# A change to a kernel

A Trainium2 kernel in Tile. Each change is traced through the code before it is run; then its result is given, and at the end why.

## The inputs

From the reference program:

~~~python
D_MODEL = 1024
BATCH = 1
SEQ = 256
DEPTH = 2
GRID_W = 64
CTX_LEN = 256
N_EVEN = (DEPTH + 1) // 2
N_ODD = DEPTH // 2
MLA_HEADS = 8
QK_NOPE_DIM = 64
QK_ROPE_DIM = 32
QK_HEAD_DIM = QK_NOPE_DIM + QK_ROPE_DIM
V_HEAD_DIM = 64
Q_LORA_RANK = 384
KV_LORA_RANK = 256
QK_SCALE = QK_HEAD_DIM ** -0.5
ROPE_BASE = 10000.0
BLOCK_Q = 128
CONV_GROUPS = 8
CONV_GROUP_DIM = 64
CONV_DIM = CONV_GROUPS * CONV_GROUP_DIM
CONV_WIDTH = 3
CONV_OFFSET = Q_LORA_RANK + KV_LORA_RANK + QK_ROPE_DIM
IN_PROJ_DIM = CONV_OFFSET + 3 * CONV_DIM
MIX_OUT_DIM = MLA_HEADS * V_HEAD_DIM + CONV_DIM
FOURIER_GROUPS = 4
FOURIER_GROUP_DIM = D_MODEL // FOURIER_GROUPS
D_FF = ((8 * D_MODEL + 3 * 256 - 1) // (3 * 256)) * 256
EPS = 1e-6
DEPTH_2 = 1
MIX_WIDTH = D_MODEL
HEAD_DIM = 64
ATTN_WIDTH = MIX_WIDTH // 2
N_Q_HEADS = ATTN_WIDTH // HEAD_DIM
N_KV_HEADS = 2
KV_GROUP = N_Q_HEADS // N_KV_HEADS
KV_WIDTH = N_KV_HEADS * HEAD_DIM
WINDOW = 128
ATTN_BLOCK = 128
LRU_BLOCKS = 8
LRU_C = 8.0
def setup_inputs(seed=0):
    out = dict(first_inputs(seed))
    for name, value in second_inputs(seed + 1).items():
        if name != "x":
            out[name + "_2"] = value
    return out
def setup_inputs(seed=0):
    import zlib
    import numpy as np
    out = dict(_drawn_inputs(seed))
    spreads = {}
    factors = {'ctx': 2.976,
     'norm2_g': 2.867,
     'q_norm_g': 8.0,
     'kv_norm_g': 8.0,
     'q_gain': 8.0,
     'k_gain': 8.0,
     'g_mix_2': 3.084,
     'conv_b_2': 16.395,
     'b_rg_a_2': 64.0,
     'b_rg_x_2': 63.091,
     'sinks_2': 64.0,
     'g_attn_out_2': 25.178,
     'g_lru_out_2': 26.847,
     'b_router_2': 44.168,
     'b_gu_2': 60.262,
     'b_down_2': 64.0,
     'b_ada_2': 2.77,
     'g_ffn_2': 8.0}
    for name, (base, spread) in spreads.items():
        noise = np.random.default_rng([zlib.crc32(name.encode()), seed]).standard_normal(out[name].shape)
        drawn = base * np.exp(spread * noise) if base else spread * noise
        out[name] = __import__('jax').numpy.asarray(drawn.astype(out[name].dtype))
    for name, factor in factors.items():
        out[name] = (out[name] * factor).astype(out[name].dtype)
    return out
~~~

## The kernel

This version passes the check below. Parts that the changes do not touch are left out, as marked.

~~~python
from contextlib import ExitStack
import concourse.bass as bass
import concourse.tile as tile
from concourse import mybir
from concourse.bass import ds
from concourse.masks import make_identity
from concourse._compat import with_exitstack
F32 = mybir.dt.float32
F32R = mybir.dt.float32r
BF16 = mybir.dt.bfloat16
I32 = mybir.dt.int32
AF = mybir.ActivationFunctionType
ALU = mybir.AluOpType
AX = mybir.AxisListType
PSUM = bass.MemoryType.PSUM
EPS = 1e-6
D = 1024
T = 256
NK = D // 128
NF = 22
NE = 32
CAPS = [128, 96, 128] + [96] * 5 + [64] * 10 + [32] * 14
BLOCKS = ([[0], [1, 31], [8, 9], [18, 19], [10, 11], [2]] + [[3 + j, 30 - j] for j in range(5)]
          + [[12 + 2 * j, 13 + 2 * j] for j in range(3)] + [[20 + 2 * j, 21 + 2 * j] for j in range(3)])
PIECES = [(0, 512), (512, 256), (768, 256)]
QSCALE = 96 ** -0.5
BIG = 3e38
C_U = 0
# ... lines 29 to 33 left out
C_ROUTE = 353
# ... lines 35 to 67 left out
def kernel_body(ctx: ExitStack, tc: tile.TileContext, I, cst_in, att_in, dft_in, out, dbg=None):
# ... lines 69 to 71 left out
    V = nc.vector
    mm = nc.tensor.matmul
    const = ctx.enter_context(tc.tile_pool(name="const", bufs=1))
# ... lines 75 to 82 left out
    ps_acc, ps_mm, ps_aux = Banks(0, 1, 2, 3), Banks(4, 5), Banks(6, 7)
    ident = const.tile([128, 128], F32, name="ident")
    make_identity(nc, ident)
    cst = const.tile([128, C_ROUTE], F32, name="cst")
# ... lines 87 to 90 left out
    class Ring:
# ... lines 92 to 103 left out
        def add(self, load, units=()):
# ... lines 105 to 128 left out
        def done(self, i):
            self.finished.add(i)
            self.fill()
        def ahead(self):
            while self.u_split < min(len(self.units), self.u_used + self.la, self.hold):
# ... lines 134 to 136 left out
                src = view(self.tiles[i])
# ... lines 138 to 177 left out
    def u_cols(n, c0, w=128, base=0):
# ... lines 179 to 200 left out
    def add_ffn(layer, between=None):
        w1, w3, w2 = I["ffn_w1"][layer], I["ffn_w3"][layer], I["ffn_w2"][layer]
        for f0 in range(0, NF, 4):
            n = min(4, NF - f0)
            c0 = f0 * 128
# ... lines 206 to 255 left out
    ring.add(spec_cols(w_in2, 0, 512), [u_q(i) for i in range(4)])
# ... lines 257 to 265 left out
    ring.add(spec_rows(w_out2, 4, 4), [u_rows(D, j) for j in range(4)])
    ring.add(load_wattn, [u_rows(D, j) for j in range(4)])
    w_gu, w_dn = I["w_gu_2"][0], I["w_down_2"][0]
    def expert(e, by_cols=False):
        gu = w_gu[ds(e, 1)].rearrange("o (q k p) n -> q p (o k) n", k=2, p=128)
# ... lines 271 to 304 left out
    mods = {k: const.tile([128, 48], F32, name=f"mod{k}") for k in (0, 1, 2, "c")}
# ... lines 306 to 308 left out
    pc = p1.enter_context(tc.tile_pool(name="pc", bufs=1))
    att = pc.tile([128, C_ATT], F32, name="att")
    vt0 = pc.tile([128, 128], F32, name="vt0")
    cT = pc.tile([128, NK, 32], F32, name="cT")
    c2T = pc.tile([128, NK, 32], F32, name="c2T")
    qkg = pc.tile([128, 2, 96], F32, name="qkg")
    gcol = pc.tile([96, 2], F32, name="gcol")
    sinkb = pc.tile([128, 8], F32, name="sinkb")
# ... lines 317 to 324 left out
        mm(ps, w[0], x[0], start=start, stop=False)
        mm(ps, w[0], x[1], start=False, stop=False)
        mm(ps, w[1], x[0], start=False, stop=stop)
    def by_k(unit, width=128, nk=NK):
        return [u[:, :nk * width].rearrange("p (k n) -> p k n", k=nk) for u in unit]
    def gemm(ps, unit, x, nk=NK, width=128):
# ... lines 331 to 333 left out
    def gemm3(pss, units, x):
        ws = [by_k(u) for u in units]
        for j, ks in ((0, (0, 1)), (1, (0, 1)), (0, (2, 3, 4)), (1, (2, 3, 4)), (2, (0, 1, 2, 3, 4)), (0, (5, 6, 7)), (1, (5, 6, 7)),
                      (2, (5, 6, 7))):
            for k in ks:
                mm3(pss[j], (ws[j][0][:, k], ws[j][1][:, k]), (x[0][:, k], x[1][:, k]), k == 0, k == NK - 1)
    class Stats:
        def __init__(self, bank, n, width):
            self.ps = bank("ssq")
            self.n, self.scale = n, float(width) ** -0.5
            self.sqs, self.i = [], 0
        def sq(self, src):
            t = wk.tile([128, T], F32, tag="sq", name="sq", bufs=4)
            act(t, src, AF.Square, scale=self.scale)
            self.sqs.append([t[:, 128 * a:128 * a + 128] for a in range(2)])
        def mm(self, most=NK):
            for _ in range(min(most, len(self.sqs) - self.i)):
                for a in range(2):
                    mm(self.ps[:, a:a + 1], self.sqs[self.i][a], ones[:, 0:1],
                       start=(self.i == a == 0), stop=(self.i == self.n - 1 and a == 1))
                self.i += 1
        def rsqrt(self):
            self.r = wk.tile([128, 2], F32, tag="r2", name="r2", bufs=2)
            act(self.r, self.ps[:, :2], AF.Sqrt, bias=eps)
            V.reciprocal(self.r, self.r)
        def spread(self):
            for a in range(2):
                mm(self.ps[:, 256 + 128 * a:384 + 128 * a], self.r[:, a:a + 1].to_broadcast([128, 128]), ident, start=True, stop=True)
            return self.ps[:, 256:]
    def stats(src, n, width, bank):
        st = Stats(bank, n, width)
        for k in range(n):
            st.sq(src(k))
# ... lines 367 to 371 left out
    def affine(g, mod, c0):
        A = wk.tile([128, NK], F32, tag="affA", name="affA", bufs=2)
        V.scalar_tensor_tensor(A, mod[:, c0 + 8:c0 + 16], 1.0, g, op0=ALU.add, op1=ALU.mult)
        return A, mod[:, c0:c0 + 8]
    def split(hi, lo, src):
        act(hi, src, AF.Identity)
        V.tensor_tensor(lo, src, hi.bitcast(F32), ALU.subtract)
    def modulate(src, rs, A, B, dst, between=None):
        fs = []
        for k in range(NK + 1):
            if between and k in between:
                between[k]()
            if k < NK:
                f = wk.tile([128, T], F32, tag="nt", name="nt", bufs=3)
                V.scalar_tensor_tensor(f, src[:, k], A[:, k:k + 1], rs, op0=ALU.mult, op1=ALU.mult)
                act(dst[0][:, k], f, AF.Identity, bias=B[:, k:k + 1])
# ... lines 388 to 391 left out
    def norm_in(st, step, A, B, dst, between=None):
# ... lines 393 to 401 left out
        modulate(xT, rs, A, B, dst, between)
    class Ada:
        def __init__(self, key, g, bank):
            self.key, self.g, self.bank = key, g, bank
            self.stat = c2T if key == 2 else cT
            bias = (vt0[:, 0:48], vt0[:, 48:96], vt1[:, 0:48])[key]
            self.outs = [(0, mods[key], bias)] + ([(1, mods["c"], bias)] if (key, g) == (0, 0) else [])
        def step(self, q):
            rid = ada_specs[self.key, self.g][q]
            assert rid < ring.loaded
# ... lines 412 to 414 left out
            for kk in range(2):
                k = 2 * q + kk
                for c in range(4):
                    mm(self.ps[32 * c:32 * c + 32, :], self.stat[:, k], raw[:, kk, 512 * c:512 * c + 512],
                       start=(k == 0), stop=(k == NK - 1))
            ring.done(rid)
        def evac(self):
            self.ev = wk.tile([128, 512], F32, tag="adaev", name="adaev", bufs=1)
            act(self.ev, self.ps, AF.Identity)
        def finish(self, bank=None):
# ... lines 425 to 428 left out
            for j in range(4):
                nc.tensor.transpose(pt[:, 128 * j:128 * j + 128], self.ev[:, 128 * j:128 * j + 128], ident)
            pv = pt.rearrange("p (j q c) -> p q j c", j=4, q=4)
            for c, mod, bias in self.outs:
                V.tensor_tensor(mod[:, 16 * g:16 * g + 16].rearrange("p (q j) -> p q j", q=4), pv[:, :, :, c],
                                bias[:, 16 * g:16 * g + 16].rearrange("p (q j) -> p q j", q=4), ALU.add)
    mr = ExitStack()
    mxr = mr.enter_context(tc.tile_pool(name="mxr", bufs=1, side="right"))
# ... lines 437 to 440 left out
    xt = t8([128, 2, D], F32, "xt")
    nc.sync.dma_start(xt, I["x"][0].rearrange("(a p) d -> p a d", p=128))
    vc = mx.tile([24, 128], F32, tag="qs", bufs=2, name="vc")
    for j, nm in enumerate(("c", "c_ctx", "c_2")):
        a = I[nm]
# ... lines 446 to 448 left out
    ct = t8([128, 2, D], F32, "ct")
    v0 = mx.tile([128, 128], F32, tag="qs", bufs=2, name="v0")
    nc.gpsimd.dma_start(v0[0:96, :], I["ada_b"].rearrange("l (a b) -> (l a) b", b=128))
    nc.gpsimd.dma_start(v0[96:112, :], I["norm1_g"].rearrange("l (a b) -> (l a) b", b=128))
    nc.gpsimd.dma_start(v0[112:128, :], I["norm2_g"].rearrange("l (a b) -> (l a) b", b=128))
# ... lines 454 to 458 left out
    nc.gpsimd.dma_start(v1[r0:r0 + 4, :].rearrange("p (h b) -> p h b", h=2),
                        I["g_attn_out_2"][0].rearrange("(h a b) -> a h b", h=2, b=64))
    NV1 = r0 + 4
    def row(ap, n):
        return bass.AP(tensor=ap.tensor, offset=ap.offset, ap=[[0, 128], [1, n]])
    nc.gpsimd.dma_start(qkg[:, 0], row(I["q_gain"], 96))
    nc.gpsimd.dma_start(qkg[:, 1], row(I["k_gain"], 96))
    nc.gpsimd.dma_start(sinkb, row(I["sinks_2"], 8))
    V.memset(gcol, 1.0)
    for j, nm in enumerate(("q_gain", "k_gain")):
        nc.gpsimd.dma_start(gcol[0:64, j:j + 1], I[nm][0, 0:64].rearrange("(a b) -> a b", b=1))
    V.memset(cT, 0.0)
    V.memset(c2T, 0.0)
    pv = ps_aux("pvc")
    nc.tensor.transpose(pv[:, :24], vc, ident[:24, :24])
    pvr = pv[:, :24].rearrange("p (j k) -> p k j", j=3)
    act(cT[:, :, 0:2], pvr[:, :, 0:2], AF.Silu)
    act(c2T[:, :, 0:1], pvr[:, :, 2:3], AF.Identity)
    def vcol(key, n):
        return vt1[:, VT1[key]:VT1[key] + n]
    def to_feature(src, dst):
        pb = Banks(6, 7)
        for j in range(4):
            ps = pb("tr")
            for k2 in range(2):
                for a in range(2):
                    nc.tensor.transpose(ps[:, 256 * k2 + 128 * a:256 * k2 + 128 * a + 128],
                                        src[:, a, (2 * j + k2) * 128:(2 * j + k2 + 1) * 128], ident)
# ... lines 487 to 489 left out
    st = stats(lambda k: xT[:, k], NK, D, Banks(4))
    for q in range(3):
        ada.step(q)
        if q == 0:
            rs = st.spread()
            nc.sync.dma_start(ct, I["ctx"][0].rearrange("(a p) d -> p a d", p=128))
    pv = Banks(6)("pv0")
    nc.tensor.transpose(pv[:, :128], v0, ident)
# ... lines 498 to 502 left out
    A, B = affine(vt0[:, 96:104], mods[0], 0)
# ... lines 504 to 519 left out
    st = stats(lambda k: cxT[:, k], NK, D, Banks(7))
    pv = Banks(6)("pv1")
    nc.tensor.transpose(pv[:, :NV1], v1[:NV1, :], ident[:NV1, :NV1])
    V.tensor_copy(vt1[:, :NV1], pv[:, :NV1])
    A, B = affine(vt0[:, 96:104], mods["c"], 0)
    ring.la = 2
    ring.ahead()
    for j in range(3):
        act(sqq[:, j], pss[j], AF.Square, scale=384 ** -0.5)
# ... lines 529 to 535 left out
    def conv_c(j):
        ps = pg("cvc")
        gemm(ps[:, :T], ring.take(), h)
        act(cc[:, j], ps[:, :T], AF.Identity)
# ... lines 540 to 542 left out
    for j in range(2):
        u = ring.take()
        ps = pg("ckv")
        gemm(ps[:, :T], u, h)
        gemm(ps[:, T:], u, hc)
        act(sqk[:, j], ps, AF.Square, scale=256 ** -0.5)
        act(ckg[:, j], ps, AF.Identity, scale=vcol("kvng", 2)[:, j:j + 1])
    u = ring.take()
    ps = pg("kpe")
    gemm(ps[:32, :T], u, h, width=32)
    gemm(ps[:32, T:], u, hc, width=32)
    act(kpT, ps[:32], AF.Identity)
    sT = (mxr.tile([128, 4, T], F32R, name="sThi"), mxr.tile([128, 4, T], F32R, name="sTlo"))
    aT = (mxr.tile([128, 4, T], F32R, name="aThi"), mxr.tile([128, 4, T], F32R, name="aTlo"))
    def conv_u(j):
        ps = pg("cvu")
        gemm(ps[:, :T], ring.take(), h)
        def rest():
            zz = mx.tile([128, T + 2], F32, tag="zz", bufs=2, name="zz")
            V.memset(zz[:, 0:1], 0.0)
            V.memset(zz[:, T + 1:T + 2], 0.0)
            V.tensor_tensor(zz[:, 1:T + 1], ps[:, :T], cc[:, j], ALU.mult)
            cw = vcol("cw", 12).rearrange("p (w a) -> p w a", w=3)
            V.tensor_scalar(cc[:, j], zz[:, 0:T], cw[:, 0, j:j + 1], None, op0=ALU.mult)
            for w in (1, 2):
                V.scalar_tensor_tensor(cc[:, j], zz[:, w:w + T], cw[:, w, j:j + 1], cc[:, j], op0=ALU.mult, op1=ALU.add)
        later.append(rest)
    def conv_b(j):
        ps = pg("cvb")
        gemm(ps[:, :T], ring.take(), h)
        def rest():
            V.tensor_tensor(cc[:, j], ps[:, :T], cc[:, j], ALU.mult)
            split(sT[0][:, j], sT[1][:, j], cc[:, j])
        later.append(rest)
# ... lines 577 to 579 left out
    ps = ps_aux("ssq6")
# ... lines 581 to 586 left out
    act(r6, ps[:, :6], AF.Sqrt, bias=eps)
    V.reciprocal(r6, r6)
    kpe = mx.tile([128, 4, 32], F32, name="kpe")
    ps = ps_aux("kpet")
    for a in range(4):
        nc.tensor.transpose(ps[:, 32 * a:32 * a + 32], kpT[:, 128 * a:128 * a + 128], ident[:32, :32])
# ... lines 593 to 595 left out
    def rope(dst, src, a, nh):
        s = src.rearrange("p h (r x d) -> p h r x d", r=2, x=2)
        d = dst.rearrange("p h (r x d) -> p h r x d", r=2, x=2)
        c = cs(C_COS, a)[:, None].to_broadcast([128, nh, 2, 8])
        sn = cs(C_SIN, a)[:, None].to_broadcast([128, nh, 2, 8])
# ... lines 601 to 613 left out
    def heads_to_T(src, dst, gc, a):
        for hh in range(2):
            ps = ps_aux("hT")
            for j in range(4):
                nc.tensor.transpose(ps[:96, 128 * j:128 * j + 128], src[:, 4 * hh + j], ident)
            d = dst[0][:, 4 * hh:4 * hh + 4] if len(dst) == 1 else dst[hh]
            act(d[:, :, 128 * a:128 * a + 128], ps[:96].rearrange("p (j t) -> p j t", j=4), AF.Identity, scale=gc)
    raw_uq = ring.tiles[r_uq][:, :2304].rearrange("p (k n) -> p k n", k=3)
    raw_ukv = ring.tiles[r_ukv][:, :2048].rearrange("p (k n) -> p k n", k=2)
    def q_part(a):
        qs = mx.tile([128, 8, 96], F32, tag="qs", name="qs", bufs=2)
        for hh in range(2):
# ... lines 626 to 629 left out
            act(qs[:, 4 * hh:4 * hh + 4], ps[:, :384].rearrange("p (j d) -> p j d", j=4), AF.Identity,
                scale=r6[:, a:a + 1])
# ... lines 632 to 634 left out
        V.tensor_reduce(ms, tmp, axis=AX.X, op=ALU.add)
        act(ms, ms, AF.Sqrt, bias=eps, scale=1.0 / 96)
        V.reciprocal(ms, ms)
        V.tensor_tensor(qs, qs, ms[:, :, None].to_broadcast([128, 8, 96]), ALU.mult)
        V.tensor_tensor(tmp[:, :, 64:96], qs[:, :, 64:96], qkg[:, 0, 64:96][:, None].to_broadcast([128, 8, 32]), ALU.mult)
        rope(qs[:, :, 64:96], tmp[:, :, 64:96], a, 8)
        return lambda: heads_to_T(qs, qT, gcol[:, 0:1], a)
    def k_part(a):
        kn = mx.tile([128, 8, 64], F32, tag="kn", bufs=1, name="kn")
        for hh in range(2):
# ... lines 645 to 649 left out
            act(kn[:, 4 * hh:4 * hh + 4], pr[:, :, 0:64], AF.Identity, scale=r6[:, 2 + a:3 + a])
            act(vv[:, a, 4 * hh:4 * hh + 4], pr[:, :, 64:128], AF.Identity, scale=r6[:, 2 + a:3 + a])
# ... lines 652 to 658 left out
        V.tensor_scalar(ms, ms, sp1, None, op0=ALU.add)
        act(ms, ms, AF.Sqrt, bias=eps, scale=1.0 / 96)
        V.reciprocal(ms, ms)
        V.tensor_tensor(kf[:, :, 0:64], kn, ms[:, :, None].to_broadcast([128, 8, 64]), ALU.mult)
# ... lines 663 to 669 left out
        V.tensor_tensor(kf[:, :, 64:96], kr.to_broadcast([128, 8, 32]), ms[:, :, None].to_broadcast([128, 8, 32]), ALU.mult)
# ... lines 671 to 674 left out
    ring.done(r_uq)
# ... lines 676 to 688 left out
    ring.done(r_ukv)
# ... lines 690 to 715 left out
    def soft_exp(i):
        if i < len(steps):
# ... lines 718 to 722 left out
            act(p, ps, AF.Exp, bias=m1[:, 0:1], scale=QSCALE, accum_out=m1[:, 1:2])
# ... lines 724 to 728 left out
    for i, (hd, a) in enumerate(steps):
# ... lines 730 to 739 left out
        pp = ps_aux("pT")
        for j in range(4):
            nc.tensor.transpose(pp[:, 128 * j:128 * j + 128], p[:, 128 * j:128 * j + 128], ident)
        act(pT[hd][:, :, 128 * a:128 * a + 128], pp.rearrange("p (j t) -> p j t", j=4), AF.Identity)
        if a == 1 and hd % 2 == 1:
# ... lines 745 to 749 left out
            def rest(pav=pav, n=hd // 2):
                act(aT[0][:, n], pav[:, :T], AF.Identity)
                V.tensor_tensor(aT[1][:, n], pav[:, :T], aT[0][:, n].bitcast(F32), ALU.subtract)
            later.append(rest)
# ... lines 754 to 762 left out
    def out_proj(xa, xb, gate, st):
        pr = Banks(4, 5)
        order = [4, 5, 6, 7, 0, 1, 2, 3]
        for n in range(NK):
# ... lines 767 to 769 left out
            for i, k in enumerate(order):
# ... lines 771 to 775 left out
    st = Stats(Banks(7), NK, D)
    out_proj(aT, sT, mods[0][:, 16:24], st)
# ... lines 778 to 785 left out
    rq = ctx.enter_context(tc.tile_pool(name="rq", bufs=1, side="right"))
    bias = rq.tile([96, 3 * D], BF16, name="bias")
# ... lines 788 to 792 left out
    def ffn(mod, gain, st, gap, mid=None, extra=()):
# ... lines 794 to 797 left out
        accs = [ps_acc(f"w2_{j}") for j in range(4)]
        pr = Banks(4, 5)
        nst = Stats(Banks(7), NK, D)
# ... lines 801 to 814 left out
        for f in range(NF):
            if f == 0:
                u1, u3 = ring.take(2)
                p1_, p3_ = pr("h1")[:, :T], pr("h3")[:, :T]
                ws = [by_k(u) for u in (u1, u3)]
                for k in range(NK + 4):
                    for j, ps in enumerate((p1_, p3_)):
                        i = k - 4 * j
                        if 0 <= i < NK:
                            mm3(ps, (ws[j][0][:, i], ws[j][1][:, i]), (h[0][:, i], h[1][:, i]), i == 0, i == NK - 1)
# ... lines 825 to 852 left out
    st = ffn(mods[0], vt0[:, 112:120], st, Ada(1, 0, Banks(6)), Ada(1, 2, Banks(6)))
# ... lines 854 to 857 left out
    A, B = affine(vt0[:, 104:112], mods[1], 0)
    norm_in(st, gap.step, A, B, h)
    s3 = ExitStack()
    yp = s3.enter_context(tc.tile_pool(name="yp", bufs=1))
# ... lines 862 to 865 left out
    def dft_features(g):
        Y = (yp.tile([128, 2, 512], F32R, tag="Yhi", name="Yhi", bufs=2), yp.tile([128, 2, 512], F32R, tag="Ylo", name="Ylo", bufs=2))
        for a in range(2):
            ps = p_y("y1")
            for k in range(2):
                sl = slice(128 * a, 128 * a + 128)
                mm3(ps, (h[0][:, 2 * g + k, sl], h[1][:, 2 * g + k, sl]), (tw[0][:, k], tw[1][:, k]), k == 0, k == 1)
            for s, sg in ((0, 1.0), (1, -1.0)):
                sl = slice(256 * s, 256 * s + 256)
                act(Y[0][:, a, sl], ps[:, sl], AF.Identity, scale=sg)
                V.scalar_tensor_tensor(Y[1][:, a, sl], ps[:, sl], sg, Y[0][:, a, sl].bitcast(F32), op0=ALU.mult, op1=ALU.subtract)
        Ys[g] = Y
    def dft_tokens(g):
        Y = Ys.pop(g)
        for lh in range(2):
            ps = p_z("y2")[:, :T]
            n = 0
            for a in range(2):
                for s in range(2):
                    c0 = 256 * s + 128 * lh
                    mm3(ps, (Y[0][:, a, c0:c0 + 128], Y[1][:, a, c0:c0 + 128]),
                        (tw[0][:, a, 256 * s:256 * s + 256], tw[1][:, a, 256 * s:256 * s + 256]), n == 0, n == 3)
                    n += 1
            act(ff[0][:, 2 * g + lh], ps, AF.Identity)
# ... lines 890 to 898 left out
    st = Stats(Banks(7), NK, D)
    for n in range(NK):
        ps = p_y("wf")[:, :T]
# ... lines 902 to 904 left out
        V.scalar_tensor_tensor(xT[:, n], ps, mods[1][:, 16 + n:17 + n], xT[:, n], op0=ALU.mult, op1=ALU.add)
# ... lines 906 to 913 left out
    def load_bias(i):
        t = bp.tile([96, 512], F32, tag="braw", name="braw", bufs=2)
        src = I["b_gu_2"][0][:, 512 * i:512 * i + 512] if i < 4 else I["b_down_2"][0][:, 512 * (i - 4):512 * (i - 4) + 512]
        for j in range(3):
            nc.gpsimd.dma_start(t[32 * j:32 * j + 32], src)
# ... lines 919 to 921 left out
    nc.gpsimd.dma_start(wr, I["w_router_2"][0].rearrange("(k p) e -> p k e", p=128))
    nc.gpsimd.dma_start(brow, row(I["b_router_2"], NE))
    nc.gpsimd.dma_start(cst, cst_in)
    def split_bias(i, step):
        c = slice(512 * i, 512 * i + 512)
        if step == 0:
            V.tensor_copy(bias[:, c], braw[i])
        else:
            for j in ((1, 2), (2,))[step - 1]:
                sl = slice(32 * j, 32 * j + 32)
                V.tensor_tensor(braw[i][sl], braw[i][sl], bias[sl, c], ALU.subtract)
                V.tensor_copy(bias[sl, c], braw[i][sl])
# ... lines 934 to 955 left out
    st = ffn(mods[1], vt0[:, 120:128], st, Ada(2, 0, Banks(6)),
# ... lines 957 to 963 left out
    A, B = affine(vcol("g_mix", 8), mods[2], 0)
# ... lines 965 to 972 left out
    for j, nm in enumerate(("w_rg_a_2", "w_rg_x_2")):
        V.memset(wg[j], 0.0)
        for e in range(2):
            nc.gpsimd.dma_start(wg[j][64 * e:64 * e + 64, :, 64 * e:64 * e + 64],
                                I[nm][0].rearrange("(a e) i j -> e i a j", e=2)[e])
# ... lines 978 to 982 left out
    def conv2(j, ps):
        act(xc[:, j], ps, AF.Identity, bias=vcol("cb2", 4)[:, j:j + 1], scale=cw2[:, 3, j:j + 1])
# ... lines 985 to 988 left out
    def product(name, ps=None):
# ... lines 990 to 1000 left out
    for i in range(4):
        conv2(i, pss[i])
        act(q2[:, i], product("q2"), AF.Identity)
    def gates(j):
        ps = b4("gate")
        for e in range(2):
            mm(ps[:, T * e:T * e + T], wg[e][:, j], xc[:, j], start=True, stop=True)
        act(gr[:, j], ps[:, :T], AF.Sigmoid, bias=vcol("ba", 4)[:, j:j + 1])
        act(gi[:, j], ps[:, T:], AF.Sigmoid, bias=vcol("bx", 4)[:, j:j + 1])
    b4 = Banks(0, 1, 2, 6)
    for j in range(4):
        gates(j)
    for j in range(4):
        act(th[:, j], gr[:, j], AF.Tanh, scale=ls[:, 5, j:j + 1])
    kz = m2.tile([128, 2, T], F32, name="kz")
    V.memset(kz, 0.0)
    ps = product("k2")
    act(kz[0:64, 0], ps[0:64], AF.Identity)
    act(kz[64:128, 1], ps[64:128], AF.Identity)
    ps = product("v2")
    vT = m2.tile([128, T], F32, name="vT")
    act(vT, ps, AF.Identity)
    v2 = m2.tile([128, 2, 128], F32, name="v2")
    ps = ps_aux("v2t")
    for a in range(2):
        nc.tensor.transpose(ps[:, 128 * a:128 * a + 128], vT[:, 128 * a:128 * a + 128], ident)
# ... lines 1027 to 1029 left out
    V.tensor_copy(identb, ident)
# ... lines 1031 to 1036 left out
    def scores2(g):
        for b in range(2):
            ps = psp.tile([128, 512], F32, tag=f"b{P_S[g][b]}", name="sc2")
            sc2[g, b] = ps
            if g == 0:
                mm(ps, identb, maskb[:, 1:2].to_broadcast([128, 4, 128]), start=True, stop=False)
                for i in range(2):
                    mm(ps[:, T * i:T * i + T], q2[:, 2 * b + i, 0:128], kz[:, :, 0:128], start=False, stop=(i == 1))
            else:
                mm(ps, identb, maskb[:, None].to_broadcast([128, 2, 2, 128]), start=True, stop=False)
                mm(ps, q2[:, 2 * (g - 1) + b, 128:256], kz, start=False, stop=True)
    def soft2(g):
# ... lines 1049 to 1058 left out
        for c in range(nh):
            act(p[:, c], sc2[g, c // m][:, L * (c % m):L * (c % m) + L], AF.Exp, bias=sm[:, 1, c:c + 1], scale=0.125,
# ... lines 1061 to 1063 left out
    def norm2(g):
# ... lines 1065 to 1068 left out
        for b in range(2):
            sl = slice(nh // 2 * b, nh // 2 * b + nh // 2)
            V.tensor_tensor(p[:, sl], p[:, sl], sm[:, 3, sl][:, :, None].to_broadcast([128, nh // 2, L]), ALU.mult)
    def trans2(g):
        pf = p2[g].rearrange("p h l -> p (h l)")
        t = m2.tile([128, 8, 128], F32, tag=("pT0", "pT1", "q2")[g], name="pT2")
        for b in range(2):
            ps = b6("pT2")
            for j in range(4):
                nc.tensor.transpose(ps[:, 128 * j:128 * j + 128], pf[:, 128 * (4 * b + j):128 * (4 * b + j) + 128], ident)
            act(t[:, 4 * b:4 * b + 4], ps.rearrange("p (j t) -> p j t", j=4), AF.Identity)
# ... lines 1080 to 1089 left out
    for j in range(4):
        act(gr[:, j], gr[:, j], AF.Exp, scale=ls[:, 4, j:j + 1])
    pxg = []
    def gate_x(b):
        ps = pg("xg")
        for j in range(2):
            product("xg", ps[:, T * j:T * j + T])
# ... lines 1097 to 1103 left out
    V.scalar_tensor_tensor(th, u2, 1.0, th, op0=ALU.add, op1=ALU.mult)
    V.tensor_scalar(th, th, 0.0, None, op0=ALU.max)
# ... lines 1106 to 1124 left out
    act(sq_l, lru, AF.Square, scale=512 ** -0.5)
# ... lines 1126 to 1135 left out
    for c in range(2):
        act(sqa[:, c], O[c].rearrange("p (i t) -> p i t", i=4), AF.Square, scale=512 ** -0.5)
# ... lines 1138 to 1154 left out
    for k in range(5):
        if k < 4:
            f = wk.tile([128, T], F32, tag="nt", name="nt", bufs=3)
            V.scalar_tensor_tensor(f, lru[:, k], vcol("glru", 4)[:, k:k + 1], rs_l, op0=ALU.mult, op1=ALU.mult)
            act(mg[0][:, 4 + k], f, AF.Identity)
# ... lines 1160 to 1164 left out
    for c in range(2):
        sl = slice(128 * c, 128 * c + 128)
        f = m2.tile([128, 4, 128], F32, tag=f"pT{c}", name="af")
        V.tensor_tensor(f, O[c].rearrange("p (i t) -> p i t", i=4), vcol("gattn", 4)[:, :, None].to_broadcast([128, 4, 128]), ALU.mult)
        V.tensor_tensor(f, f, rs_a[:, None, sl].to_broadcast([128, 4, 128]), ALU.mult)
        split(mg[0][:, 0:4, sl], mg[1][:, 0:4, sl], f)
    s4.close()
    mq = ctx.enter_context(tc.tile_pool(name="mq", bufs=1, side="right"))
    ring.add_slots(mq, 3, "m")
    ring.fill()
    gt = mods[2][:, 16:24]
# ... lines 1176 to 1178 left out
    for k in (4, 5, 6, 7, 0, 1, 2, 3):
# ... lines 1180 to 1184 left out
        if k == 6:
            ab = rq.tile([128, 2, NK], F32, name="ab")
            A, B = affine(vcol("g_ffn", 8), mods[2], 24)
# ... lines 1188 to 1191 left out
            V.tensor_tensor(wra, wr, A[:, :, None].to_broadcast([128, NK, NE]), ALU.mult)
        if k == 7:
            ps = pg("rb")
            for j in range(NK):
                mm(ps[:, :NE], B[:, j:j + 1].to_broadcast([128, 128]), wr[:, j], start=(j == 0), stop=(j == NK - 1))
            V.tensor_tensor(brow, brow, ps[:, :NE], ALU.add)
    if dbg == "mix2":
        for n in range(NK):
            V.scalar_tensor_tensor(xT[:, n], half(n), gt[:, n:n + 1], xT[:, n], op0=ALU.mult, op1=ALU.add)
    if finish("mix2"):
        return
    p1.close()
    mc = ctx.enter_context(tc.tile_pool(name="mc", bufs=1, side="right"))
    mn = ctx.enter_context(tc.tile_pool(name="mn", bufs=1))
    ring.add_slots(mn, 3, "n")
    ring.fill()
    iota = cst[:, C_IOTA:C_IOTA + 128]
    esel = cst[:, C_SEL:C_SEL + NE]
    xtok = mc.tile([128, 2, D], F32, name="xtok")
    oh0 = mc.tile([96, 128], BF16, name="oh0")
    V.tensor_copy(oh0, esel[0:96, 0:1].to_broadcast([96, 128]))
    mask = mc.tile([128, 2, NE], BF16, name="mask")
    s6 = ExitStack()
    rt = s6.enter_context(tc.tile_pool(name="rt", bufs=1))
# ... lines 1216 to 1221 stand in the diff
    p_t = [[psp.tile([128, 512], F32, tag=f"b{(0, 1, 4, 5)[2 * j + a]}", name="xt") for j in range(2)] for a in range(2)]
    p_lg = []
    def turned(n):
        for a in range(2):
            nc.tensor.transpose(p_t[a][n // 4][:, 128 * (n % 4):128 * (n % 4) + 128], xT[:, n, 128 * a:128 * a + 128], ident)
    def logits(n):
        for a in range(2):
            mm(p_lg[a][:, :NE], xT[:, n, 128 * a:128 * a + 128], wra[:, n], start=(n == 0), stop=(n == NK - 1))
    for n in range(NK):
        V.scalar_tensor_tensor(xT[:, n], half(n), gt[:, n:n + 1], xT[:, n], op0=ALU.mult, op1=ALU.add)
        if n == 3:
            p_lg += [psp.tile([128, 512], F32, tag=f"b{2 + a}", name="lgp") for a in range(2)]
        turned(n)
        if n == 3:
            for a in range(2):
                act(junk, p_t[a][0], AF.Square, scale=float(D) ** -0.5, accum_out=ssp[:, a, 0:1])
        if n == 6:
            logits(0)
    for a in range(2):
        act(junk, p_t[a][1], AF.Square, scale=float(D) ** -0.5, accum_out=ssp[:, a, 1:2])
# ... lines 1242 to 1246 left out
    act(rtok, rtok, AF.Sqrt, bias=eps)
    V.reciprocal(rtok, rtok)
    for a in range(2):
        act(xtok[:, a, 512:], p_t[a][1], AF.Identity)
# ... lines 1251 to 1254 left out
    def start_gu(oh, n, cs=range(4)):
        gu = []
        for c in cs:
            gu.append(ps_acc(f"gu{c}"))
            mm(gu[-1][:n], oh[:, :n], bias[:, 512 * c:512 * c + 512], start=True, stop=False)
        return gu
    gu = start_gu(oh0, CAPS[0], (0, 1))
# ... lines 1262 to 1276 left out
    for a in range(2):
        act(ex[:, a], lg[:, a], AF.Exp, bias=mx0[:, a, 0:1])
    ps = pr("pos")
# ... lines 1280 to 1282 left out
    p_cnt = ps_mm("cnt")
    for a in range(2):
        mm(p_cnt[:, :NE], onesb, mask[:, a], start=(a == 0), stop=(a == 1))
    gu += start_gu(oh0, CAPS[0], (2, 3))
    def gates_all():
# ... lines 1288 to 1290 left out
        V.tensor_tensor(gateu, gateu, mx0[:, :, 1:2].to_broadcast([128, 2, NE]), ALU.mult)
# ... lines 1292 to 1299 left out
    def rank():
        V.tensor_copy(cnts, p_cnt[:, :NE])
        V.scalar_tensor_tensor(rk[:, 1], cnts, 64.0, cst[:, C_KEY:C_KEY + NE], op0=ALU.mult, op1=ALU.add)
# ... lines 1303 to 1307 left out
    def expert_ids():
        ps = ps_mm("ex")
        mm(ps[0:1, 0:NE], cst[0:NE, C_EV:C_EV + 1], P[0:NE], start=True, stop=True)
        V.tensor_copy(exi, ps[0:1, 0:NE])
        V.tensor_copy(exf, ps[0:1, 0:NE])
    def overflow():
        ps = ps_mm("nr")
        mm(ps[:, :NE], ones[0:NE], rk[0:NE, 0], start=True, stop=True)
        V.tensor_tensor(rk[:, 1], ps[:, :NE], cst[:, C_CAP:C_CAP + NE], ALU.subtract)
# ... lines 1317 to 1322 left out
    def turn():
        ps = ps_mm("pgT")
        for j in range(2):
            for a in range(2):
                nc.tensor.transpose(ps[0:NE, 256 * j + 128 * a:256 * j + 128 * a + 128], pg2[:, j, a], ident)
        t = new_gy()[0:NE, 0:512]
        V.tensor_copy(t, ps[0:NE])
        pgT.append(t)
    def by_rank():
        ps = ps_mm("pgP")
# ... lines 1333 to 1340 left out
    mp = ctx.enter_context(tc.tile_pool(name="mp", bufs=1))
    acc = const.tile([128, 2, D], F32, tag="x", name="acc")
    order = []
    for b in BLOCKS:
        offs = [sum(CAPS[r] for r in b[:j]) for j in range(len(b))]
        order.append([(r, slice(o, o + CAPS[r])) for r, o in zip(b, offs)])
    assert sorted(r for b in BLOCKS for r in b) == list(range(NE))
    LAST = len(order) - 1
    def add_block(b):
        ls = [expert(nc.sync.value_load(exi[0:1, r:r + 1], min_val=0, max_val=NE - 1), b is order[LAST]) for r, _ in b if r > 1]
        ids = [[ring.add(l[q]) for l in ls] for q in range(6)]
        if b[0][0] == 1:
            return [[i] + l for i, l in zip(moe_raw[1], ids)]
        return ids
    raws = {0: [[i] for i in moe_raw[0]]}
    def onehots(name, parts, pos, scale):
        t = mp.tile([128, 2, 128], F32, tag=name, name=name, bufs=1)
        for j, sl in enumerate(parts):
            for a in range(2):
                V.tensor_scalar(t[:, a, sl], iota[:, :sl.stop - sl.start], pos[j][a], scale[j][a], op0=ALU.is_equal, op1=ALU.mult)
        return t
    def onehot(parts, cols):
        oh = mp.tile([96, 128], BF16, tag="oh", name="oh", bufs=2)
        for sl, c in zip(parts, cols):
            V.tensor_copy(oh[:, sl], c.to_broadcast([96, sl.stop - sl.start]))
        return oh
    def gather(S, n, j):
        ps = ps_aux("xg")
        for k in range(4):
            f = 4 * j + k
            for a in range(2):
                mm(ps[:, 128 * k:128 * k + n], xtok[:, a, 128 * f:128 * f + 128], S[:, a, :n], start=(a == 0), stop=(a == 1))
        return ps
    def modulated(ps, n, j, xg):
        for k in range(4):
            f = 4 * j + k
            act(xg[:, f, :n], ps[:, 128 * k:128 * k + n], AF.Identity, bias=B[:, f:f + 1], scale=A[:, f:f + 1])
    def new_xg():
        return mp.tile([128, NK, 128], F32, tag="xg", name="xg", bufs=1)
    def back(W, n):
        ps = ps_aux("WT")
        for a in range(2):
            nc.tensor.transpose(ps[:n, 128 * a:128 * a + 128], W[:, a, :n], ident)
# ... lines 1384 to 1398 stand in the diff
    def new_gy():
        return mp.tile([128, D], F32, tag="gy", name="gy", bufs=1)
    def new_aT():
        return mp.tile([128, NK, 128], F32, tag="aT", name="aT", bufs=1)
    def expert_act(gu, n, aT):
        gy = new_gy()
        g = [gy[:n, 512 * c:512 * c + 512] for c in range(2)]
        s = [aT[:n, 4 * c:4 * c + 4].rearrange("p k s -> p (k s)") for c in range(2)]
        for c in range(2):
            V.tensor_scalar(g[c], gu[c][:n], 7.0, None, op0=ALU.min)
            act(s[c], g[c], AF.Sigmoid, scale=1.702)
        for c in range(2):
            V.tensor_tensor(g[c], g[c], s[c], ALU.mult)
            V.tensor_scalar(s[c], gu[2 + c][:n], 7.0, -7.0, op0=ALU.min, op1=ALU.max)
            V.scalar_tensor_tensor(g[c], s[c], 1.0, g[c], op0=ALU.add, op1=ALU.mult)
        return gy
    def act_T(g, n, c, aT):
        ps = ps_aux("aT")
        for k in range(4):
            nc.tensor.transpose(ps[:, 128 * k:128 * k + n], g[:n, 512 * c + 128 * k:512 * c + 128 * k + 128], ident[:n, :n])
        act(aT[:, 4 * c:4 * c + 4, :n], ps.rearrange("p (k s) -> p k s", k=4)[:, :, :n], AF.Identity)
    def start_y(oh, n):
        ys = [ps_mm(f"y{c}") for c in range(2)]
        for c in range(2):
            mm(ys[c][:n], oh[:, :n], bias[:, 2 * D + 512 * c:2 * D + 512 * c + 512], start=True, stop=False)
        return ys
    def down(ys, aT, weights, parts, q, between=None):
        ws = [w.rearrange("p (k n) -> p k n", k=4) for w in weights(4 + q)]
        for kk in range(4):
            k = 4 * q + kk
            if kk == 2 and between:
                between()
            for c in range(2):
# ... lines 1432 to 1441 stand in the diff
                else:
                    V.tensor_tensor(acc[:, a, sl], acc[:, a, sl], ps, ALU.add)
    def block_weights(i):
        def weights(q, done=False):
            if done:
                for r in raws[i][q]:
                    ring.done(r)
                return None
            return [ring.tiles[r] for r in raws[i][q]]
        return weights
# ... lines 1452 to 1462 stand in the diff
    def queue(n):
        nonlocal nq
        while nq < min(n, len(order)):
            raws[nq] = add_block(order[nq])
            nq += 1
        ring.fill()
    class Final:
# ... lines 1470 to 1482 stand in the diff
        def start(self):
            self.r = mp.tile([128, 2, 4], F32, tag="fin", name="fin", bufs=1)
            self.sq = mp.tile([128, 512], F32, tag="xg", name="sq", bufs=1)
        def piece(self, j, sl):
            for a in range(2):
                act(self.sq[:, :sl.stop - sl.start], acc[:, a, sl], AF.Square, scale=float(D) ** -0.5, accum_out=self.r[:, a, j:j + 1])
                if j == 0:
                    V.tensor_tensor(self.o[:, a, sl], acc[:, a, sl], self.gf[:, sl], ALU.mult)
        def write(self):
            r = self.r[:, :, 3]
            V.tensor_reduce(r, self.r[:, :, 0:3], axis=AX.X, op=ALU.add)
            act(r, r, AF.Sqrt, bias=eps)
            V.reciprocal(r, r)
            for a in range(2):
                act(self.o[:, a, :512], self.o[:, a, :512], AF.Identity, scale=r[:, a:a + 1])
                V.scalar_tensor_tensor(self.o[:, a, 512:], acc[:, a, 512:], r[:, a:a + 1], self.gf[:, 512:], op0=ALU.mult, op1=ALU.mult)
                nc.sync.dma_start(out[0].rearrange("(a p) d -> p a d", p=128)[:, a], self.o[:, a])
    def overflow_items():
# ... lines 1501 to 1503 left out
        with tc.For_i(0, trips, 1):
# ... lines 1505 to 1507 left out
            V.scalar_tensor_tensor(ot[:, 1], ov[:, 0], cnt, ot[:, 0], op0=ALU.is_gt, op1=ALU.mult)
            def pick(src, col, n=128):
                V.scalar_tensor_tensor(ot[:n, 0], src, 1.0, ot[:n, 1], op0=ALU.mult, op1=ALU.mult, accum_out=o1[:n, col:col + 1])
                return o1[:, col:col + 1]
            first = pick(ov[:, 1], 1)
            cap = pick(cst[:, C_CAP:C_CAP + NE], 2)
            V.tensor_tensor(o1[:, 3:4], cnt, first, ALU.subtract)
            V.scalar_tensor_tensor(o1[:, 3:4], o1[:, 3:4], 128.0, cap, op0=ALU.mult, op1=ALU.add)
            pos = [pick(posm[:, a], 4 + a) for a in range(2)]
            V.tensor_scalar(o1[:, 4:6], o1[:, 4:6], o1[:, 3:4], None, op0=ALU.subtract)
            gts = [pick(gateP[:, a], 6 + a) for a in range(2)]
            ecol = pick(P, 8)
            pick(exf, 9, 1)
            ei = mp.tile([1, 1], I32, tag="ei", name="ei", bufs=1)
            V.tensor_copy(ei, o1[0:1, 9:10])
            parts = [slice(0, 128)]
            S, W = onehots("S", parts, [pos], [rts]), onehots("W", parts, [pos], [gts])
# ... lines 1525 to 1535 stand in the diff
            WT = back(W, 128)
            gu = start_gu(oh, 128)
            gate_up(gu, xg, weights, parts)
            g = expert_act(gu, 128, aT)
            for c in range(2):
                act_T(g, 128, c, aT)
            ys = start_y(oh, 128)
            for q in range(2):
                down(ys, aT, weights, parts, q)
            y = new_gy()
            for c in range(2):
                V.tensor_tensor(y[:, 512 * c:512 * c + 512], ys[c], final.gt[:, 512 * c:512 * c + 512], ALU.mult)
            combine(y, WT, 128)
            final.start()
            for j, (c0, w) in enumerate(PIECES):
                final.piece(j, slice(c0, c0 + w))
            final.write()
            V.tensor_scalar(cnt, cnt, 1.0, None, op0=ALU.add)
    parts = [sl for _, sl in order[0]]
    n = extent(parts)
    S = maps(0, "S")
    xg = new_xg()
    for j in range(2):
        modulated(gather(S, n, j), n, j, xg)
    rank()
    gates_all()
    oh, WT, prev = oh0, None, []
    def gates():
# ... lines 1564 to 1579 stand in the diff
        aT = new_aT()
        g = expert_act(gu, n, aT)
        ps = gather(S, m, 0)
        act_T(g, n, 0, aT)
        modulated(ps, m, 0, xg)
        ys = start_y(oh, n)
# ... lines 1586 to 1624 stand in the diff
_INS = ['x', 'c', 'ctx', 'c_ctx', 'ada_w', 'ada_b', 'norm1_g', 'norm2_g', 'w_in', 'q_norm_g', 'kv_norm_g', 'w_uq',
        'w_ukv', 'q_gain', 'k_gain', 'conv_w', 'w_o', 'w_fourier', 'ffn_w1', 'ffn_w3', 'ffn_w2', 'c_2', 'w_ada_2',
        'b_ada_2', 'g_mix_2', 'w_in_2', 'conv_w_2', 'conv_b_2', 'w_rg_a_2', 'b_rg_a_2', 'w_rg_x_2', 'b_rg_x_2',
        'lru_lambda_2', 'sinks_2', 'g_attn_out_2', 'g_lru_out_2', 'w_out_2', 'g_ffn_2', 'w_router_2', 'b_router_2',
        'w_gu_2', 'b_gu_2', 'w_down_2', 'b_down_2', 'g_final_2']
_OUTS = [((1, 256, 1024), 'float32')]
def kernel(**inputs):
    import numpy as _np
    import concourse.bacc as _bacc
    import concourse.tile as _tile
    from concourse import mybir as _mybir
    from concourse.bass_utils import run_bass_kernel_spmd as _run
    nc = _bacc.Bacc("TRN2", target_bir_lowering=False, num_devices=1)
    arrays, args = {}, {}
    for name in _INS:
        a = _np.ascontiguousarray(inputs[name])
        arrays[f"in_{name}_dram"] = a
        args[name] = nc.dram_tensor(f"in_{name}_dram", a.shape, _mybir.dt.from_np(a.dtype), kind="ExternalInput").ap()
    consts = []
    for name, a in zip(("cst", "att", "dft"), _constants()):
# ... lines 1645 to 1652 left out
~~~

## The check

Each version is built for the chip and then run in the instruction-level simulator with its race detector on. The run must end, and the outputs must be finite and agree with the reference within bounds. A version can fail by a data race, a semaphore race, a deadlock, NaN or inf, wrong values, a read of memory that it has not written, or a refusal by the build. The simulator fills memory that was never written with NaN and refuses most reads of bytes that still belong to an earlier tile. Tile gives a tile its slot at its first write; tiles of one tag take their slots in the order in which the code first writes them, while other ready work may be reordered; a deadlock over slots is found when the kernel is built.

## Change 1, to the kernel above

~~~diff
--- before.py
+++ after.py
@@ -1216,6 +1216,8 @@
     ub = rt.tile([128, 2, 128], BF16, name="ub")
     V.tensor_copy(ub[:, 0], cst[:, C_U:C_U + 128])
     V.memset(ub[:, 1], 1.0)
+    g_fin = cst[0:NK, C_U:C_U + 128]
+    nc.gpsimd.dma_start(g_fin, I["g_final_2"].rearrange("(k p) -> k p", p=128))
     umat, onesb = ub[:, 0], ub[:, 1]
     ssp = rt.tile([128, 2, 2], F32, name="ssp")
     junk = rt.tile([128, 512], F32, name="junk")
@@ -1384,15 +1386,19 @@
         WT = mp.tile([128, T], F32, tag="WT", name="WT", bufs=2)
         act(WT[:n], ps[:n, :T], AF.Identity)
         return WT
-    def gate_up(gu, xg, weights, parts, between=()):
+    def narrow(gu, c, sl):
+        return gu[c][sl]
+    def wide(gu, c, sl):
+        return gu[c // 2][64 * (c % 2) + sl.start:64 * (c % 2) + sl.stop]
+    def gate_up(gu, xg, weights, parts, between=(), place=narrow):
         between = list(between)
         for q in range(4):
             ws = [w.rearrange("p (k n) -> p k n", k=2) for w in weights(q)]
             for kk in range(2):
                 k = 2 * q + kk
                 for c in range(4):
-                    for j, sl in enumerate(parts):
-                        mm(gu[c][sl], xg[:, k, sl], ws[j][:, kk, 512 * c:512 * c + 512], start=False, stop=(k == NK - 1))
+                    for e, sl in enumerate(parts):
+                        mm(place(gu, c, sl), xg[:, k, sl], ws[e][:, kk, 512 * c:512 * c + 512], start=False, stop=(k == NK - 1))
             weights(q, True)
             if between:
                 between.pop(0)()
@@ -1432,10 +1438,11 @@
                 for j, sl in enumerate(parts):
                     mm(ys[c][sl], aT[:, k, sl], ws[j][:, kk, 512 * c:512 * c + 512], start=False, stop=(k == NK - 1))
         weights(4 + q, True)
-    def combine(y, WT, n, first=False, sls=(slice(0, 512), slice(512, 1024))):
-        for sl in sls:
+    def combine(y, WT, n, first=False):
+        for c in range(2):
             for a in range(2):
-                ps = ps_aux("cb")[:, :sl.stop - sl.start]
+                ps = ps_aux("cb")
+                sl = slice(512 * c, 512 * c + 512)
                 mm(ps, WT[:n, 128 * a:128 * a + 128], y[:n, sl], start=True, stop=True)
                 if first:
                     V.tensor_copy(acc[:, a, sl], ps)
@@ -1452,11 +1459,12 @@
     def extent(parts):
         return parts[-1].stop
     rts = [rtok[:, a:a + 1] for a in range(2)]
-    def maps(i, name):
+    def maps(i, name, times=1):
         parts = [sl for _, sl in order[i]]
         src = [(r, (posu, gateu) if r < 2 else (posm, gateP)) for r, _ in order[i]]
         pos = [[z[0][:, a, r:r + 1] for a in range(2)] for r, z in src]
-        return onehots(name, parts, pos, [rts if name == "S" else [z[1][:, a, r:r + 1] for a in range(2)] for r, z in src])
+        parts = [slice(sl.start + 64 * j, sl.stop + 64 * j) for j in range(times) for sl in parts]
+        return onehots(name, parts, pos * times, times * [rts if name == "S" else [z[1][:, a, r:r + 1] for a in range(2)] for r, z in src])
     def bias_map(i):
         return onehot([sl for _, sl in order[i]], [(esel if r < 2 else P)[0:96, r:r + 1] for r, _ in order[i]])
     nq = 1
@@ -1470,13 +1478,16 @@
         def __init__(self, t):
             self.o = t[:, :2 * D].rearrange("p (a d) -> p a d", a=2)
             self.gt, self.gf = t[:, 2 * D:3 * D], t[:, 3 * D:]
-            nc.gpsimd.dma_start(self.gf, row(I["g_final_2"], D))
             for c in range(2):
+                sl = slice(512 * c, 512 * c + 512)
                 ps = ps_aux("gt")
+                pf = ps_aux("gf")
                 for k in range(4):
-                    col = 40 + 4 * c + k
-                    mm(ps[:, 128 * k:128 * k + 128], mods[2][:, col:col + 1].to_broadcast([128, 128]), ident, start=True, stop=True)
-                act(self.gt[:, 512 * c:512 * c + 512], ps, AF.Identity)
+                    d = 4 * c + k
+                    mm(ps[:, 128 * k:128 * k + 128], mods[2][:, 40 + d:41 + d].to_broadcast([128, 128]), ident, start=True, stop=True)
+                    mm(pf[:, 128 * k:128 * k + 128], ident[0:NK, d:d + 1].to_broadcast([NK, 128]), g_fin, start=True, stop=True)
+                act(self.gt[:, sl], ps, AF.Identity)
+                act(self.gf[:, sl], pf, AF.Identity)
             for a in range(2):
                 V.tensor_tensor(acc[:, a], acc[:, a], self.gt, ALU.mult)
                 V.tensor_tensor(acc[:, a], acc[:, a], xtok[:, a], ALU.add)
@@ -1525,11 +1536,10 @@
             oh = onehot(parts, [ecol[0:96]])
             loads = expert(nc.sync.value_load(ei[0:1, 0:1], min_val=0, max_val=NE - 1))
             def weights(q, done=False):
-                if done:
-                    return None
-                t = mq.tile([128, 4096], F32, tag=f"m{q % 3}", name=f"ow{q}", bufs=1)
-                loads[q](t)
-                return [t]
+                if not done:
+                    t = mq.tile([128, 4096], F32, tag=f"m{q % 3}", name=f"ow{q}", bufs=1)
+                    loads[q](t)
+                    return [t]
             xg, aT = new_xg(), new_aT()
             for j in range(2):
                 modulated(gather(S, 128, j), 128, j, xg)
@@ -1564,16 +1574,16 @@
         nonlocal WT
         WT = back(maps(0, "W"), n)
         ids()
-    def rest(S, W, n):
+    def rest(S, W, n, n_w):
         nonlocal WT
         modulated(gather(S, n, 1), n, 1, xg)
-        WT = back(W, n)
+        WT = back(W, n_w)
     def add_prev():
         combine(*prev.pop())
     for i, b in enumerate(order[:LAST]):
-        gate_up(gu, xg, block_weights(i), parts, [lambda: rest(S, W, n), add_prev] if i == 1 else [add_prev] if i else [gates, turn, by_rank])
+        gate_up(gu, xg, block_weights(i), parts, [lambda: rest(S, W, n, n), add_prev] if i == 1 else [add_prev] if i else [gates, turn, by_rank])
         queue(i + 4)
-        S, W, oh_n = maps(i + 1, "S"), maps(i + 1, "W"), bias_map(i + 1)
+        S, W, oh_n = maps(i + 1, "S"), maps(i + 1, "W", 2 if i + 1 == LAST else 1), bias_map(i + 1)
         parts_n = [sl for _, sl in order[i + 1]]
         m = extent(parts_n)
         xg = new_xg()
@@ -1586,39 +1596,61 @@
         down(ys, aT, block_weights(i), parts, 0, lambda: act_T(g, n, 1, aT))
         prev.append((WT, n, i == 0))
         if i:
-            rest(S, W, m)
+            rest(S, W, m, 128 if i + 1 == LAST else m)
         down(ys, aT, block_weights(i), parts, 1)
         y = new_gy()
         for c in range(2):
             act(y[:n, 512 * c:512 * c + 512], ys[c][:n], AF.Identity)
         prev[0] = (y, *prev[0])
         parts, n, oh = parts_n, m, oh_n
-        gu = start_gu(oh, n)
+        if i < LAST - 1:
+            gu = start_gu(oh, n)
+    assert parts == [slice(0, 32), slice(32, 64)]
+    def start_wide(c0, w):
+        ps = ps_acc("wide")[:, :w]
+        for h in range(2):
+            mm(ps[64 * h:64 * h + 64], oh[:, :64], bias[:, c0 + w * h:c0 + w * h + w], start=True, stop=False)
+        return ps
+    gu = [start_wide(D * c, 512) for c in range(2)]
     wts = block_weights(LAST)
     fins = []
     def new_final():
         slot = next(z for z in ring.slots if z[2] in raws[LAST][0] + raws[LAST][1] and z[1][0] != "m")
         fins.append(Final(slot[0].tile([128, 4096], F32, tag=slot[1], name="of", bufs=1)))
-    gate_up(gu, xg, wts, parts, [add_prev, new_final])
+    gate_up(gu, xg, wts, parts, [add_prev, new_final], wide)
     final = fins[0]
     aT = new_aT()
-    g = expert_act(gu, n, aT)
+    y = new_gy()
+    g, s = y[:, :512], aT[:, 4:8].rearrange("p k s -> p (k s)")
+    V.tensor_scalar(g, gu[0], 7.0, None, op0=ALU.min)
+    act(s, g, AF.Sigmoid, scale=1.702)
     act(mc.tile([128, 1], F32, name="warm2"), eps, AF.Sqrt)
-    for c in range(2):
-        act_T(g, n, c, aT)
+    V.tensor_scalar(y[:, 512:], gu[1], 7.0, -7.0, op0=ALU.min, op1=ALU.max)
+    V.scalar_tensor_tensor(g, y[:, 512:], 1.0, g, op0=ALU.add, op1=ALU.mult)
+    V.tensor_tensor(g, g, s, ALU.mult)
+    act_T(g, 128, 0, aT)
     final.start()
     y = new_gy()
-    for j, (c0, w) in enumerate(PIECES):
-        sl = slice(c0, c0 + w)
-        ps = ps_acc("yp")[:, :w]
-        mm(ps[:n], oh[:, :n], bias[:, 2 * D + c0:2 * D + c0 + w], start=True, stop=False)
-        o = (0, 0, NK * PIECES[1][1])[j]
-        for t, p in zip(wts(4 + min(j, 1)), parts):
-            t = t[:, o:o + NK * w].rearrange("p (k n) -> p k n", k=NK)
-            for k in range(NK):
-                mm(ps[p], aT[:, k, p], t[:, k], start=False, stop=(k == NK - 1))
-        V.tensor_tensor(y[:n, sl], ps[:n], final.gt[:n, sl], ALU.mult)
-        combine(y, WT, n, sls=[sl])
+    for j, (c0, w2) in enumerate(PIECES):
+        w = w2 // 2
+        ps = start_wide(2 * D + c0, w)
+        o = NK * (c0 - PIECES[min(j, 1)][0])
+        ws = [t[:, o:o + NK * w2].rearrange("p (k n) -> p k n", k=NK) for t in wts(4 + min(j, 1))]
+        for k in range(NK):
+            for h in range(2):
+                for p, t in zip(parts, ws):
+                    mm(ps[64 * h + p.start:64 * h + p.stop], aT[:, k % 4, 64 * (k // 4) + p.start:64 * (k // 4) + p.stop],
+                       t[:, k, w * h:w * h + w], start=False, stop=(k == NK - 1))
+        for h in range(2):
+            p = slice(64 * h, 64 * h + 64)
+            V.tensor_tensor(y[p, c0:c0 + w], ps[p], final.gt[p, c0 + w * h:c0 + w * h + w], ALU.mult)
+        sl = slice(c0, c0 + w2)
+        for a in range(2):
+            pc = ps_aux("cb")[:, :w2]
+            for h in range(2):
+                p = slice(64 * h, 64 * h + 64)
+                mm(pc[:, w * h:w * h + w], WT[p, 128 * a:128 * a + 128], y[p, c0:c0 + w], start=True, stop=True)
+            V.tensor_tensor(acc[:, a, sl], acc[:, a, sl], pc, ALU.add)
         final.piece(j, sl)
     final.write()
     overflow_items()
~~~

### Trace

1. Hunks in order.
- H1: `g_fin = cst[0:8, 0:128]`; a GpSimd DMA writes `g_final_2` there as [8,128].
- H2: `narrow`/`wide` placement for `gate_up`.
- H3: `combine` loses `sls`.
- H4: `maps` gains `times`; parts shifted by 64.
- H5: `Final` drops the `gf` DMA; builds `gf` by matmul through `pf = ps_aux("gf")` (banks 6, 7).
- H6: overflow `weights` rewritten.
- H7: `rest` gains `n_w`; last block's W made with `times=2`.
- H8: last block uses two `ps_acc` banks of 128 partitions, a new activation, new down matmuls, an inline combine through `ps_aux("cb")`.

2. H1: does the DMA spoil live constants? `V.tensor_copy(ub[:, 0], cst[:, C_U:C_U + 128])` is written before it on the same tile, so Tile orders the write after that read. The printed later uses are `umat = ub[:, 0]` and `C_IOTA`, `C_SEL`, `C_KEY`, `C_EV`, `C_CAP`; their offsets are left out. Both sides are F32, 512-byte rows.

3. H5: `pf[m, n] = sum_p ident[p, d] * g_fin[p, n] = g_fin[d, n] = g_final[128d + n]`. With c=0, d=0..3 this fills `gf[:, 0:512]`; with c=1, d=4..7 the rest. Both operands start at partition 0 with K=8. `ps` and `pf` are live together and `ps_aux` has two banks. Each matmul has `start=True, stop=True`, so clearing bits loses no sum. `gf` is complete before `final.piece(0)` reads it.

4. H3, H6: `combine` gives the old default slices; `weights(q, True)` still returns None. Behaviour is unchanged.

5. H4, H7: LAST block is `[24, 25]`. CAPS: indices 0-2, 3-7 (96), 8-17 (64), 18-31 (32), so parts are 0:32 and 32:64 and the assert holds. With `times=2`: parts 0:32, 32:64, 64:96, 96:128; `pos * 2` is [e0, e1, e0, e1]. `W[:, a, :128]` is fully written. `rest(S, W, m, 128)` runs at i = LAST-1 = 15 (17 blocks), so `WT[0:128]` is written and rows 64:128 repeat rows 0:64. The lambda at i == 1 passes `n, n`, as before.

6. `start_wide(0, 512)`: h=0 writes partitions 0:64 with bias columns 0:512, h=1 partitions 64:128 with 512:1024. `start_wide(1024, 512)` does likewise for 1024:2048. The Trainium skill, PSUM — Partial Sum Buffer, states that a first matmul clears written-bits only on the bank × quadrants it writes, so h=1 leaves h=0's bits set. `wide(gu, c, sl)`: c=0 → `gu[0][0:32], [32:64]`; c=1 → `gu[0][64:96], [96:128]`; c=2, 3 → `gu[1]`. Weight columns `512*c` match the bias. All use rows 0:128 (column tiles only).

7. Activation: `g = min(gu[0], 7)`, `s = sigmoid`, `y[:, 512:] = clamp(gu[1])`, `g = (up+1)*g*s`. All 128 partitions are written and all SBUF inputs start at 0. `s` sits in `aT[:, 4:8]`; `act_T(g, 128, 0, aT)` writes `aT[:, 0:4]`. After the transpose, `aT[f, k, 0:64]` holds feature 128k+f, and `aT[f, k, 64:128]` feature 512+128k+f. The read `aT[:, k % 4, 64*(k//4) + p]` gives chunk k for k=0..7. The layout agrees.

8. Slots: tag `gy` has bufs=1. The first `y` is written after `add_prev` has consumed the previous one; the second `y` after `act_T` has read `g`. `final.start()` takes `xg`, whose readers are the earlier matmuls. `new_final` runs after `add_prev` as before. `ps_acc` hands out two, then three tiles. No cycle appears.

9. Pieces: j=0: c0=0, w=256, o=0; j=1: c0=512, w=128, o=0; j=2: c0=768, o=8·256=2048, equal to the old `NK * PIECES[1][1]`. `t[:, k, w*h:w*h+w]` and bias `2D + c0 + w*h` match. `y[64h:64h+64, c0:c0+w]` takes output columns `c0 + w*h`; `ps[p]`, `final.gt[p]`, `y[p]` all start at 64h, and only one input is SBUF. Every `y` region read was written just before.

10. Inline combine: `pc = ps_aux("cb")[:, :w2]` is one tile in one bank. For each a:
`mm(pc[:, 0:w], WT[0:64, ...], y[0:64, c0:c0+w], start=True, stop=True)` then
`mm(pc[:, w:2w], WT[64:128, ...], y[64:128, c0:c0+w], start=True, stop=True)`.
Values: each half contracts the 64 slot rows, and the second start clears bits, not data, so the sums are right. Are the two writes ordered? The first has K=64 operands at partition 0, the second K=64 at partition 64. The Trainium skill, TensorE: Matmul & The Clock Gate, states that the row position follows the operands' start partition and that matmuls in distinct row groups run concurrently, starting a few ns apart. These are row tiles (0, 0) and (64, 0) of one tiling mode. Both outputs have M=128, so they cover all four quadrants of the same bank (6 or 7).

11. Does anything separate them? They are neighbours on TensorE with no instruction between. Columns are disjoint, so no data dependency links them. Tile gives two TensorE instructions queue order only, and that does not suffice for writes from different row tiles of one tiling mode into one bank and quadrant. The Trainium skill, PSUM — Partial Sum Buffer, states that different row tiles may not access one bank at the same time, that software must synchronise them, and that such writes raise the collision error at four or more columns; here w is 256 or 128. Start and end in program order do not prevent overlap. The old `combine` used one matmul from partition 0 per tile. The conflict is first met at j=0, a=0 and recurs six times.

12. The other new matmuls: `start_wide` (K=96 from partition 0) is followed by K=128 matmuls from partition 0, the pattern already of one row origin; `pf` takes only K=8 from partition 0, in its own tile. No second row tile writes in those tiles. `acc` is updated over `sl` before `final.piece(j, sl)`. SBUF growth is nil.

13. Weighing: shapes, layouts, written-bits and slots close in steps 2-9, and every printed operand is legal. The one fault is in steps 10-11: two unsynchronised TensorE writes from row tiles 0 and 64 into one PSUM bank, present on every schedule. The arithmetic itself would be right, so the forecast is a PSUM bank conflict reported as a data race at the first inline combine.

Verdict before the run: it fails with a data race (chance of passing: 25 in 100).

### Result

The version failed with a data race.

~~~text
PsumBankConflict: PSUM bank conflict (core 0): PE WRITE(cb_12227) and the earlier PE WRITE(cb_12227) both use PSUM bank 0, partitions 0-31, and nothing orders them: the earlier instruction is PE instruction #7802 and engine PE is only synchronized with PE instructions through #7801. PSUM collision: two Tensor Engine matmuls from different row tiles (stationary operands at SBUF partitions 0 and 64, tiling mode 64x128) write the same PSUM bank quadrant (partitions 0-127 and 0-127) without ordering. The PE array runs different row tiles of one tiling mode concurrently; on trn2 this is NRT error 1004 (PSUM_COLLISION) at 4 or more fp32 columns per matmul and silently wrong sums at 1-2 columns.
Prior Instruction I-12228 :  PE Matmult wait:S[DVE_49]>=1193 out=[dt.float32@cb_12227_set:[[512, 128], [1, 256]]] in=[dt.float32@gy_12189_set:[[1024, 64], [1, 256]], dt.float32@WT_12030_set:[[256, 64], [1, 128]]] start_tensor_calc=True stop_tensor_calc=True tile_size=(64, 128) tile_position=(0, 0)  update:S[PE_49]++1
Current Instruction I-12229 :  PE Matmult wait:S[DVE_49]>=1194 out=[dt.float32@cb_12227_set+256:[[512, 128], [1, 256]]] in=[dt.float32@gy_12189_set+65536:[[1024, 64], [1, 256]], dt.float32@WT_12030_set+16384:[[256, 64], [1, 128]]] start_tensor_calc=True stop_tensor_calc=True tile_size=(64, 128) tile_position=(64, 0)  update:S[PE_49]++1
~~~

## Trying a fix

Steps 10 and 11 found it: #7802 (I-12228, position (0, 0)) and I-12229 (position (64, 0)) are the h=0 and h=1 matmuls into cb_12227. Their waits, DVE_49 1193 and 1194, order each after DVE work, not after each other. Each half needs its own tile.

~~~diff
--- before.py
+++ after.py
@@ -1647,9 +1647,10 @@
         sl = slice(c0, c0 + w2)
         for a in range(2):
-            pc = ps_aux("cb")[:, :w2]
             for h in range(2):
                 p = slice(64 * h, 64 * h + 64)
-                mm(pc[:, w * h:w * h + w], WT[p, 128 * a:128 * a + 128], y[p, c0:c0 + w], start=True, stop=True)
-            V.tensor_tensor(acc[:, a, sl], acc[:, a, sl], pc, ALU.add)
+                hs = slice(c0 + w * h, c0 + w * h + w)
+                pc = ps_aux("cb")[:, :w]
+                mm(pc, WT[p, 128 * a:128 * a + 128], y[p, c0:c0 + w], start=True, stop=True)
+                V.tensor_tensor(acc[:, a, hs], acc[:, a, hs], pc, ALU.add)
         final.piece(j, sl)
     final.write()
~~~

Each tile now has one matmul from one row tile. A later tile in its bank waits for the add that reads it, and that add waits for the matmul. The two `hs` slices cover `sl` before `final.piece`. The count grows to twelve tiles and twelve adds, with no more SBUF and no tile held across another allocation. What remains is a fault in the final write or the overflow loop that this one hid; steps 2 to 9 suggest none. Chance of passing: 88 in 100.

The patched version passed the check.

The run confirms that the patched version builds, runs race-free and agrees with the reference in the simulator; it was not run on a chip. The patch cures the fault: a second half that came to the same bank would wait for the first half's add. It gives up the one add per `a` over both halves, now two narrower ones. That the halves alternate between banks 6 and 7 is likely, resting on the left-out `Banks`.

## Why change 1 failed

The deciding rule is in the message and in the Trainium skill's page PSUM — Partial Sum Buffer: different row tiles may not write one bank's quadrant at the same time, and software must order them. Before the change `combine` issued one matmul, from partition 0, per `cb` tile, so no second row tile wrote there. A chip would be harmed (not run): the page reports error 1004 at 4 or more columns, and w is 256 or 128.

The trace in hindsight. The forecast was right, by the right cause. Step 10 found the two row tiles in one `cb` tile, and step 11 showed that nothing orders them. Step 11 miscounts in "recurs six times": three pieces times two values of `a` give six pairs in all, the first included. Step 12 holds for `start_wide`: in each of its banks it is followed by K=128 matmuls, and all their operands start at partition 0. The message names bank 0 where step 10 wrote "(6 or 7)"; how the numbers of `Banks` map to physical banks rests on left-out lines. Step 2 rested on left-out offsets, step 8 partly on left-out slot code. The patched version keeps those lines and passes, which settles both in the simulator only.

To carry over. When a change packs data into both partition halves and contracts each half with its own matmul, compare the start partitions of the operands of neighbouring matmuls. If they lie in different row tiles of one tiling mode and the outputs share a quadrant of one bank, the second write must be ordered after the first, or each matmul must have its own PSUM tile, even when the columns are disjoint.
